# A change to a kernel

A Trainium2 kernel in raw Bass. Each change is traced through the code before it is run; then its result is given, and at the end why.

## The inputs

From the reference program:

~~~python
D_MODEL = 1024
BATCH = 1
SEQ = 1024
DEPTH = 1
DEC_BATCH = 8
DEC_SEQ = 4
PAST_LEN = 8192
PAGE_SIZE = 128
HEAD_DIM = 128
MIX_WIDTH = D_MODEL // 2
N_HEADS = MIX_WIDTH // HEAD_DIM
N_BRANCH = 3
CONV_W = 4
D_FF = 4 * D_MODEL
CHUNK = 64
EPS = 1e-6
_SPLIT_SIZES = [MIX_WIDTH] * 4 + [N_HEADS] * 2 \
    + [MIX_WIDTH] * 4 + [N_HEADS] * 2 \
    + [MIX_WIDTH] * 4 \
    + [D_MODEL] * N_BRANCH
IN_COLS = sum(_SPLIT_SIZES)
kernel_name = "hybrid_mlstm_gdn_hgrn2_decode_step"
_drawn_inputs = setup_inputs
def setup_inputs(seed: int = 0) -> dict:
    key = jax.random.key(seed)
    ks = iter(jax.random.split(key, 32))
    def nrm(shape, s):
        return jax.random.normal(next(ks), shape, jnp.float32) * s
    W, H, Dh, D = MIX_WIDTH, N_HEADS, HEAD_DIM, D_MODEL
    dt = jnp.exp(jax.random.uniform(next(ks), (DEPTH, H), jnp.float32, math.log(1e-3), math.log(1e-1)))
    inp = {}
    inp['x_prompt'] = nrm((BATCH, SEQ, D), 1.0)
    inp['x_sample'] = nrm((DEC_BATCH, DEC_SEQ, D), 1.0)
    inp['state_mlstm_C'] = nrm((DEPTH, DEC_BATCH, H, Dh, Dh), 0.3)
    inp['state_mlstm_n'] = nrm((DEPTH, DEC_BATCH, H, Dh), 0.3)
    inp['state_mlstm_m'] = nrm((DEPTH, DEC_BATCH, H), 1.0)
    inp['state_gdn_S'] = nrm((DEPTH, DEC_BATCH, H, Dh, Dh), 0.3)
    inp['state_gdn_conv'] = nrm((DEPTH, DEC_BATCH, CONV_W - 1, 3 * W), 1.0)
    inp['state_hgrn_S'] = nrm((DEPTH, DEC_BATCH, H, Dh, Dh), 0.5)
    inp['norm1_w'] = 1.0 + nrm((DEPTH, D), 0.1)
    inp['w_in'] = nrm((DEPTH, D, IN_COLS), D ** -0.5)
    inp['ml_i_bias'] = nrm((DEPTH, H), 0.1)
    inp['ml_f_bias'] = jnp.linspace(3.0, 6.0, H, dtype=jnp.float32) + nrm((DEPTH, H), 0.1)
    inp['ml_norm_w'] = 1.0 + nrm((DEPTH, W), 0.1)
    inp['gd_conv_w'] = nrm((DEPTH, CONV_W, 3 * W), 0.5)
    inp['gd_A_log'] = jnp.log(jax.random.uniform(next(ks), (DEPTH, H), jnp.float32, 1.0, 16.0))
    inp['gd_dt_bias'] = dt + jnp.log(-jnp.expm1(-dt))
    inp['gd_norm_w'] = 1.0 + nrm((DEPTH, Dh), 0.1)
    inp['hg_lb_logits'] = nrm((DEPTH, W), 0.5)
    inp['hg_norm_w'] = 1.0 + nrm((DEPTH, W), 0.1)
    inp['w_branch'] = nrm((DEPTH, N_BRANCH, W, D), W ** -0.5)
    inp['w_out'] = nrm((DEPTH, D, D), D ** -0.5)
    inp['norm2_w'] = 1.0 + nrm((DEPTH, D), 0.1)
    inp['w_up'] = nrm((DEPTH, D, D_FF), D ** -0.5)
    inp['w_down'] = nrm((DEPTH, D_FF, D), 0.5 * D_FF ** -0.5)
    inp['final_norm_w'] = 1.0 + nrm((D,), 0.1)
    return inp
def setup_inputs(seed=0):
    import zlib
    import numpy as np
    out = dict(_drawn_inputs(seed))
    spreads = {}
    factors = {}
    for name, (base, spread) in spreads.items():
        noise = np.random.default_rng([zlib.crc32(name.encode()), seed]).standard_normal(out[name].shape)
        drawn = base * np.exp(spread * noise) if base else spread * noise
        out[name] = __import__('jax').numpy.asarray(drawn.astype(out[name].dtype))
    for name, factor in factors.items():
        out[name] = (out[name] * factor).astype(out[name].dtype)
    return out
~~~

## The kernel

This version passes the check below. Parts that the changes do not touch are left out, as marked.

~~~python
import math
from collections import namedtuple
from contextlib import ExitStack
import numpy as np
import concourse.bass as bass
from concourse import mybir
ALU = mybir.AluOpType
ACT = mybir.ActivationFunctionType
F32 = mybir.dt.float32
F32R = mybir.dt.float32r
P = 128
D_MODEL = 1024
SEQ = 1024
DEC_BATCH = 8
DEC_SEQ = 4
NS = DEC_BATCH * DEC_SEQ
T = SEQ + NS
# ... lines 18 to 22 left out
D_FF = 4 * D_MODEL
EPS = 1e-6
KT = D_MODEL // P
CH = 128
NCH = SEQ // CH
RP = H * NCH
TG = 3
GN = T // TG
NPIECE = 3
# ... lines 32 to 44 left out
OUT0 = MERGE0 + 24
FFN0 = OUT0 + KT
FB = 8
FT = D_FF // P // FB
# ... lines 49 to 54 left out
PC_N1, PC_N2, PC_NF, PC_MLN, PC_GDN, PC_HGN, PC_LB, PC_CONV = 0, 8, 16, 24, 28, 29, 33, 37
PC_ALL = PC_CONV + CONV_W * 12
CC_ID, CC_ONE, CC_NEGP, CC_NEGS, CC_LEV, CC_SEGP, CC_SEGS, CC_IND = 0, 128, 256, 384, 416, 1312, 1824, 1952
# ... lines 58 to 61 left out
def lin(const, step, i):
    return i * step + const
class Steps:
    def __init__(self, sem, names, credit=0):
        self.sem, self.names, self.credit, self.at = sem, names, credit, 0
    def step(self, name):
        assert self.names[self.at % len(self.names)] == name, (name, self.names[self.at % len(self.names)])
        self.at += 1
        return self.sem, 1
    def after(self, name, n=0, ahead=0):
        return self.sem, lin(self.names.index(name) + 1 + self.credit + len(self.names) * ahead, len(self.names), n)
    def all_of(self, n):
        return self.sem, lin(self.credit, len(self.names), n)
class Tile:
    def __init__(self, base, step=0, i=0):
        self.base, self.stride, self.i = base, step, i
    def next(self, k=1):
        return Tile(self.base + k, self.stride, self.i)
    @property
    def slot(self):
        return self.base % 2
    def number(self, times=1, plus=0):
        return lin(self.base * times + plus, self.stride * times, self.i)
    def uses(self, plus=0):
        return lin(self.base // 2 + plus, self.stride // 2, self.i)
    def bank(self, g):
        return (TG * self.base + g) % 2
    def bank_uses(self, g, plus=0):
        return lin((TG * self.base + g) // 2 + plus, TG * self.stride // 2, self.i)
def build(nc, xT, w_proj, w_half, w_full, par, con, rowpar, segrow, m0, conv0, st_ml, st_mn, st_gd, st_hg,
          yT, p_C, p_n, p_m, p_S, p_conv, p_H, s_C, s_n, s_m, s_S, s_conv, s_H):
    proj = nc.dram_tensor("proj", (NPROJ, P, T), F32, kind="Internal").ap()
# ... lines 94 to 96 left out
    yd = nc.dram_tensor("yd", (12, P, T), F32, kind="Internal").ap()
    with ExitStack() as ctx:
        def sb(name, shape, dt=F32):
# ... lines 100 to 106 stand in the diff
        cst = sb("cst", [P, CC_ALL])
        prm = sb("prm", [P, PC_ALL])
        tok = sb("tok", [P, 5, NCH + 1, H])
        tokc = sb("tokc", [P, 5, H])
        lbt = sb("lbt", [P, 7, H])
        ident, ones = cst[:, CC_ID:CC_ID + P], cst[:, CC_ONE:CC_ONE + P]
        arena_of = {}
        def arena(stack, name, shape, dt=F32):
# ... lines 115 to 125 stand in the diff
            r_row = arena(a, "r_row", [RP + H, 7, CH])
            r_tokens = arena(a, "r_tok", [RP + H, 3, CH])
# ... lines 128 to 141 left out
            r_tok = {TOK_W: r_tokens[:, 0, :], TOK_EWS: r_tokens[:, 1, :], TOK_KD: r_tokens[:, 2, :], TOK_BETA: r_row[:, ROW_BETA, :],
                     TOK_NG: r_in[:, 3, :]}
# ... lines 144 to 149 stand in the diff
            u_o = arena(a, "u_o", [P, 2, T])
# ... lines 151 to 156 stand in the diff
            g_k = arena(a, "g_k", [P, N4])
            g_lf = arena(a, "g_lf", [P, N4])
# ... lines 159 to 175 left out
            g_bks = [g_x[:, 0:N4], g_dq[:, N4:2 * N4]]
            g_rrs = [g_rl, g_m[:, N4 // 2:N4 // 2 + CH]]
# ... lines 178 to 183 stand in the diff
            d_lt = arena(a, "d_lt", [P, N4])
            d_tt = arena(a, "d_tt", [P, N4])
# ... lines 186 to 193 left out
            arena(a, "d_gap1", [P, 10 * T + 64 - 9728 - N4])
# ... lines 195 to 214 left out
            arena(a, "d_gap2", [P, STATES_AT - (10 * T + 64 + 14 * N4 + 8 + 13 * C4s + 24)])
            d_Ss = arena(a, "d_Ss", [P, DEC_BATCH, H, HD])
            sx_lt, sx_tt, sx_at, sx_t, sx_x, sx_zs, sx_mt = [arena(a, f"sx_{n}", [P, C4s]) for n in ("lt", "tt", "at", "t", "x", "zs", "mt")]
            sx_vn, sx_vb, sx_kd = [arena(a, f"sx_{n}", [P, N4]) for n in ("vn", "vb", "kd")]
            GdBufs = namedtuple("GdBufs", "qk v z ze pb bc de db lt tt at t x zs mt vn vb kd r tokc")
# ... lines 220 to 225 stand in the diff
            b_l = arena(a, "b_l", [P, NCH, H, 32])
            b_e = arena(a, "b_e", [P, NCH, H, 32])
            b_u = arena(a, "b_u", [P, 256])
            arena(a, "b_gap1", [P, 17800 - 12672 - 256])
# ... lines 230 to 242 stand in the diff
            mx_h = arena(a, "mx_h", [P, 4 * H * NS])
            mx_bc = arena(a, "mx_bc", [P, 3 * H * NS])
# ... lines 245 to 248 left out
            m_Ns = arena(a, "m_Ns", [P, DEC_BATCH, H])
            m_vx = arena(a, "m_vx", [NS, 2 * DEC_BATCH * HD])
# ... lines 251 to 256 stand in the diff
            e_a = arena(a, "e_a", [P, T])
            e_b = arena(a, "e_b", [P, T])
# ... lines 259 to 264 stand in the diff
        x_ld = [sem(f"x_ld{k}") for k in range(KT)]
        w_loaded = [sem(f"w_loaded{s}") for s in range(2)]
        w_hi_made, w_lo_made, groups_done = sem("w_hi_made"), sem("w_lo_made"), sem("groups_done")
        bank_free = [sem(f"bank_free{b}") for b in range(2)]
        evacuated = sem("evacuated")
        stage_stored = [sem(f"stage_stored{s}") for s in range(2)]
        def steps(name, names, credit=0):
            return Steps(sem(name), names.split(), credit)
        def load_w(sp, t, src, kt=KT):
            if not (isinstance(t.i, int) and t.base < 2):
                sp.wait_ge(w_lo_made, t.number(plus=-1))
            sp.dma_start(w_raw[:, t.slot, 0:kt * P], src).then_inc(w_loaded[t.slot], 16)
        def load_f(sp, t, src, kt=KT):
            buf, loaded, _ = raw(t)
            sp.wait_ge(w_lo_made, t.number(plus=-2))
            sp.dma_start(buf[:, 0:kt * P], src).then_inc(loaded, 16)
# ... lines 281 to 287 stand in the diff
                act.wait_ge(groups_done, t.number(TG, -TG))
            buf, loaded, value = raw(t)
            act.wait_ge(loaded, value)
            nc.scalar.activation(w_hi[t.slot][:, 0:kt, :], buf[:, 0:kt * P].rearrange("p (k m) -> p k m", m=P),
                                 ACT.Copy).then_inc(w_hi_made, 1)
        def make_lo(pool, t, kt=KT):
            pool.wait_ge(w_hi_made, t.number(plus=1))
            nc.gpsimd.tensor_tensor(w_lo[t.slot][:, 0:kt, :], raw(t)[0][:, 0:kt * P].rearrange("p (k m) -> p k m", m=P),
                                    w_hi[t.slot][:, 0:kt, :].bitcast(F32), ALU.subtract).then_inc(w_lo_made, 1)
        def dense(pe, t, g, third, kt=KT, src=None, before=None, pieces=NPIECE):
            hi, lo = src or (xn_hi, xn_lo)
            b = t.bank(g)
            ks = range(kt) if third is None else range(kt * third // pieces, kt * (third + 1) // pieces)
            if ks[0] == 0:
                if g == 0:
                    pe.wait_ge(w_lo_made, t.number(plus=1))
                pe.wait_ge(bank_free[b], t.bank_uses(g, 1))
            cols = slice(g * GN, (g + 1) * GN)
            for k in ks:
                if before is not None:
                    before(g, k)
                last = None
                for n, (w, x) in enumerate(((w_hi, hi), (w_hi, lo), (w_lo, hi))):
                    last = nc.tensor.matmul(D[b][:, 0:GN], w[t.slot][:, k, :], x[:, k, cols],
                                            start=(k == 0 and n == 0), stop=(k == kt - 1 and n == 2))
                if k == kt - 1:
                    last.then_inc(groups_done, 1)
# ... lines 315 to 317 left out
        def evac_proj(act, t, g):
# ... lines 319 to 321 left out
            if g == 0 and not (isinstance(t.i, int) and t.base < 2):
                act.wait_ge(stage_stored[t.slot], lin(16 * stage_uses(t.base, t.slot), 8 * t.stride, t.i))
            act.wait_ge(groups_done, t.number(TG, g + 1))
            nc.scalar.activation(stage[:, t.slot, g * GN:(g + 1) * GN], D[t.bank(g)][:, 0:GN],
                                 ACT.Copy).then_inc(bank_free[t.bank(g)], 1)
            if g == TG - 1:
                act.wait_ge(bank_free[t.bank(2)], t.bank_uses(2, 2))
                act.wait_ge(bank_free[t.bank(1)], t.bank_uses(1, 2))
                at = GZ_TILE + 1 + t.base - LAST_Z if isinstance(t.i, int) and LAST_Z <= t.base < GD0 else t.number()
                act.dma_start(proj[at], stage[:, t.slot, :]).then_inc(stage_stored[t.slot], 16)
# ... lines 332 to 352 left out
        def conv_landed(eng, c):
            t = Tile(CONV0 + c)
            eng.wait_ge(bank_free[t.bank(TG - 1)], t.bank_uses(TG - 1, 2))
        def evac_conv(act, t, g):
            c = t.base - CONV0
            buf = conv_in(c)
# ... lines 359 to 362 left out
            bank = D[t.bank(g)]
# ... lines 364 to 379 left out
        def conv_post(kind, eng, op, c):
# ... lines 381 to 383 left out
            def cols(g):
# ... lines 385 to 644 left out
        def after_chunks(eng, n, of, out=None):
# ... lines 646 to 677 left out
        def hgrn_prep(kind, eng, n, ahead, part, sample):
# ... lines 679 to 780 left out
            if kind == "pool":
# ... lines 782 to 791 left out
                if part == 1:
# ... lines 793 to 803 left out
                    if sample:
                        g4 = "p (g c) -> p g c"
                        last = g_b[:, 0:C4].rearrange(g4, c=DEC_SEQ)[:, :, DEC_SEQ - 1:DEC_SEQ]
# ... lines 807 to 821 left out
        def hgrn(kind, eng, n, slot, sample, with_next=False):
# ... lines 823 to 1056 left out
        def rows(kind, eng, slot):
            last = CH - 1
# ... lines 1059 to 1070 left out
            if kind == "dve":
# ... lines 1072 to 1124 left out
                def ends(x):
# ... lines 1126 to 1254 left out
        def gdn(kind, eng, n, slot, sample, with_next=False, between=None):
# ... lines 1256 to 1633 left out
        def mlstm(kind, eng, n, slot, sample):
# ... lines 1635 to 1672 left out
            UB, ELW, EM = (hn(r_bc, k * C4) for k in range(3))
            if kind == "dve":
# ... lines 1675 to 1702 left out
                eng.tensor_tensor(tk(m_kt), tk(M[4]), tokc[0:N, TOK_EWS, :].unsqueeze(2).to_broadcast([N, H, HD]), ALU.mult).then_inc(*dve_.step("kt"))
# ... lines 1704 to 1717 left out
                if sample:
                    ends = r_bc[:, C4:2 * C4].rearrange("p (h b c) -> p b h c", b=DEC_BATCH, c=DEC_SEQ)[:, :, :, DEC_SEQ - 1]
# ... lines 1720 to 1727 left out
                else:
                    last = ELW[:, :, N - 1:N]
# ... lines 1730 to 1800 left out
            if kind == "pe":
# ... lines 1802 to 1815 left out
                i.then_inc(*pe_.step("kt"))
                slot()
                eng.wait_ge(*dve_.after("kt", n))
# ... lines 1819 to 1848 left out
                else:
# ... lines 1850 to 1852 left out
                    for h in range(H):
                        i = eng.matmul(M[0][:, h:h + 1], tk(m_kt, h), ones[:, 0:1], start=True, stop=True)
# ... lines 1855 to 1857 left out
                i = eng.matmul(M[4][:, 0:C4], ones, m_sq[:, 0:C4], start=True, stop=True)
# ... lines 1859 to 1867 left out
                    slot()
        sums = " ".join(f"q{k}" for k in range(KT))
# ... lines 1870 to 1880 stand in the diff
                if kind == "act":
                    eng.wait_ge(*dve_.after(f"a{k - 2}"))
                    for g in range(TG):
                        cols = slice(g * GN, (g + 1) * GN)
                        ready(eng, k, (g,))
                        eng.activation(sqs[k % 2][:, cols], x[:, k, cols], ACT.Square).then_inc(*act_.step(f"q{k}{g}"))
                return
            if kind == "act":
                ready(eng, k)
                if k >= 2:
                    eng.wait_ge(*dve_.after(f"a{k - 2}"))
                eng.activation(sqs[k % 2], x[:, k, :], ACT.Square).then_inc(*act_.step(f"q{k}"))
            if kind == "dve":
                eng.wait_ge(*act_.after(f"q{k}"))
                if k == 0:
                    eng.tensor_copy(total, sqs[0]).then_inc(*dve_.step("a0"))
                else:
                    eng.wait_ge(*dve_.after(f"a{k - 1}"))
                    eng.tensor_tensor(total, total, sqs[k % 2], ALU.add).then_inc(*dve_.step(f"a{k}"))
        def norm_scale(kind, eng, which, x, total, rs, tmp, col, groups=range(TG)):
            act_, dve_, pe_ = nm_act[which], nm_dve[which], nm_pe[which]
            def cols(g):
                return slice(g * GN, (g + 1) * GN)
            def piece(i):
                return tmp[i % 2][:, cols(i // 2 % TG)]
            if kind == "act":
                for g in range(TG):
                    eng.wait_ge(*pe_.after(f"s{g}"))
                    eng.activation(rs[:, cols(g)], M[g][:, 0:GN], ACT.Ln, bias=EPS, scale=1.0 / D_MODEL).then_inc(*act_.step(f"l{g}"))
                    eng.wait_ge(*act_.after(f"l{g}"))
                    eng.activation(rs[:, cols(g)], rs[:, cols(g)], ACT.Exp, scale=-0.5).then_inc(*act_.step(f"r{g}"))
                for i, (g, k) in enumerate(PIECES if which != "3" else ()):
                    eng.wait_ge(*dve_.after(f"s{i}"))
                    eng.activation(xn_hi[:, k, cols(g)], piece(i), ACT.Copy).then_inc(*act_.step(f"h{i}"))
            if kind == "dve" and which == "3":
                for g, k in PIECES:
                    if k == 0:
                        eng.wait_ge(*act_.after(f"r{g}"))
                    eng.scalar_tensor_tensor(x[:, k, cols(g)], x[:, k, cols(g)], prm[:, col + k:col + k + 1], rs[:, cols(g)], ALU.mult, ALU.mult).then_inc(*dve_.step(f"s{g}{k}"))
            elif kind == "dve":
                def low(i):
                    g, k = PIECES[i]
                    eng.wait_ge(*act_.after(f"h{i}"))
                    eng.tensor_tensor(xn_lo[:, k, cols(g)], piece(i), xn_hi[:, k, cols(g)].bitcast(F32), ALU.subtract).then_inc(*dve_.step(f"l{i}"))
                for i, (g, k) in enumerate(PIECES):
                    if k == 0:
                        eng.wait_ge(*act_.after(f"r{g}"))
                    if i >= 6:
                        eng.wait_ge(*dve_.after(f"l{i - 6}"))
                    eng.scalar_tensor_tensor(piece(i), x[:, k, cols(g)], prm[:, col + k:col + k + 1], rs[:, cols(g)], ALU.mult, ALU.mult).then_inc(*dve_.step(f"s{i}"))
                    if i:
                        low(i - 1)
                low(TG * KT - 1)
            if kind == "pe" and which == "3":
                eng.wait_ge(*dve_.after(f"a{KT - 2}"))
                for g in groups:
                    eng.matmul(M[g][:, 0:GN], ones, total[:, cols(g)], start=True, stop=False)
                    eng.wait_ge(*act_.after(f"q{KT - 1}{g}"))
                    eng.matmul(M[g][:, 0:GN], ones, tmp[1][:, cols(g)], start=False, stop=True).then_inc(*pe_.step(f"s{g}"))
            elif kind == "pe":
                eng.wait_ge(*dve_.after(f"a{KT - 1}"))
                for g in range(TG):
# ... lines 1943 to 1948 stand in the diff
        resid_ld = [sem(f"resid_ld{s}") for s in range(3)]
        f_loaded = [sem(f"f_loaded{s}") for s in range(3)]
        y_high, y_low = sem("y_high"), sem("y_low")
        gate_ld = [sem(f"gate_ld{s}") for s in range(2)]
        gate_sig, merged = sem("gate_sig"), sem("merged")
        mg_hi, mg_lo = sem("mg_hi"), sem("mg_lo")
        f_relu, f_sq, f_hi, f_lo, f_acc = sem("f_relu"), sem("f_sq"), sem("f_hi"), sem("f_lo"), sem("f_acc")
# ... lines 1956 to 1958 left out
        ybuf = [e_a[:, :], e_b[:, :]] + [e_3[:, k, :] for k in range(3)]
        def split_y(kind, eng, j):
            b, k, buf = ORDER[j // 4], j % 4, j % 5
            if kind == "sp":
# ... lines 1963 to 1968 left out
                if j >= 5:
                    eng.wait_ge(y_low, j - 4)
                eng.dma_start(ybuf[buf], yd[4 * b + k]).then_inc(y_ld[buf], 16)
            if kind == ("dve" if j < 4 else "act"):
                if j == 4 or j == 8:
                    eng.wait_ge(groups_done, TG * (NPROJ if j == 4 else MERGE0 + KT))
                eng.wait_ge(y_ld[buf], 16 * (j // 5 + 1))
                if j < 4:
                    eng.tensor_copy(Y_AT[b][0][:, k, :], ybuf[buf]).then_inc(y_high, 1)
                else:
                    eng.activation(Y_AT[b][0][:, k, :], ybuf[buf], ACT.Copy).then_inc(y_high, 1)
            if kind == "dve":
                eng.wait_ge(y_high, j + 1)
                eng.tensor_tensor(Y_AT[b][1][:, k, :], ybuf[buf], Y_AT[b][0][:, k, :].bitcast(F32), ALU.subtract).then_inc(y_low, 1)
        def split_merged(kind, eng, d):
            if kind == "act":
                eng.wait_ge(groups_done, TG * (MERGE0 + 16))
                eng.wait_ge(merged, TG * (16 + d + 1))
                eng.activation(xn_hi[:, d, :], acc[:, d, :], ACT.Copy).then_inc(mg_hi, 1)
            if kind == "dve":
                eng.wait_ge(mg_hi, d + 1)
                eng.tensor_tensor(xn_lo[:, d, :], acc[:, d, :], xn_hi[:, d, :].bitcast(F32), ALU.subtract).then_inc(mg_lo, 1)
        def merge_all(kind, eng):
# ... lines 1992 to 1995 left out
            for j0 in range(0, 24, 2):
# ... lines 1997 to 2007 left out
                if kind == "pe" and j0 % KT == 0:
                    eng.wait_ge(y_low, 4 * (j0 // KT + 1))
# ... lines 2010 to 2017 left out
        def merge_pair(kind, eng, j0, i=0, next_kt=4):
            nb = j0 // KT
            b = ORDER[nb]
            for s in range(2):
# ... lines 2022 to 2024 left out
                if kind == "gates":
                    if j0:
                        eng.wait_ge(merged, lin(TG * (j0 + s - 1), 2 * TG, i))
                    eng.dma_start(stage[:, s, :], proj[lin(GATE_TILE + KT * b + j0 % KT + s, 2, i)], ).then_inc(gate_ld[s], 16)
                if kind == "act":
                    make_hi(eng, t.next(), next_kt if s == 1 else 4)
                    eng.wait_ge(gate_ld[s], lin(16 * (j0 // 2 + 1), 16, i))
                    eng.activation(stage[:, s, :], stage[:, s, :], ACT.Sigmoid).then_inc(gate_sig, 1)
# ... lines 2033 to 2037 left out
                if kind == "dve":
                    eng.wait_ge(gate_sig, lin(j0 + s + 1, 2, i))
                    for g in range(TG):
                        cols = slice(g * GN, (g + 1) * GN)
                        eng.wait_ge(groups_done, t.number(TG, g + 1))
                        if nb == 0:
                            if j0 + s + g == 0:
                                eng.wait_ge(states_out, 16 * 3)
                            eng.tensor_tensor(acc[:, j0 % KT + s, cols], D[t.bank(g)][:, 0:GN], stage[:, s, cols], ALU.mult).then_inc(bank_free[t.bank(g)], 1)
                            eng.wait_ge(bank_free[t.bank(g)], t.bank_uses(g, 2))
                            eng.sem_inc(merged, 1)
                            continue
                        eng.tensor_tensor(e_c[:, cols], D[t.bank(g)][:, 0:GN], stage[:, s, cols], ALU.mult).then_inc(bank_free[t.bank(g)], 1)
                        eng.wait_ge(bank_free[t.bank(g)], t.bank_uses(g, 2))
                        if j0 + s + g:
                            eng.wait_ge(merged, lin(TG * (j0 + s) + g, 2 * TG, i))
                        a = acc[:, bass.ds(d, 1), cols].squeeze(1)
                        eng.tensor_tensor(a, a, e_c[:, cols], ALU.add).then_inc(merged, 1)
        def read_out(eng, t, groups=range(TG)):
            for g in groups:
                eng.wait_ge(bank_free[t.bank(g)], t.bank_uses(g, 2))
# ... lines 2059 to 2072 stand in the diff
            if kind == "pe":
                for g in range(TG):
                    dense(eng, t, g, None, before=(lambda g, k: eng.wait_ge(mg_lo, k + 1)) if d == 0 else None)
            if kind == "dve":
                eng.wait_ge(resid_ld[d % 3], 16 * (d // 3 + 1))
# ... lines 2078 to 2089 stand in the diff
                more = not (last and m == FT + KT - 1)
                blk_groups = TG * FT
                if kind == "sp":
                    if m < FT:
                        load_f(eng, t, w_full[lin(KT + m, FT, i)])
                    else:
                        load_f(eng, t, w_half[lin(24 + m - FT, KT, i)], FT)
                if kind == "pool" and more:
                    make_lo(eng, t.next(), nkt)
                if kind == "act" and more:
                    make_hi(eng, t.next(), nkt)
# ... lines 2101 to 2143 stand in the diff
            return x.rearrange("b h k v -> k (b h) v")
        def flat_bh(x):
# ... lines 2146 to 2158 left out
        def mix_program(kind, eng):
            f = Filler(kind, eng, Tile(0), SEG_ROW, 1)
            f.before = lambda g, k: eng.wait_ge(*normed("1", g)) if k == 0 else None
# ... lines 2162 to 2236 left out
        def _(sp):
# ... lines 2238 to 2329 left out
            out(of_state(s_C), flat_bh(m_Cs), states_out)
            stored_all(sp, NPROJ)
# ... lines 2332 to 2339 stand in the diff
                if k % 2:
                    cols = slice(g * GN, (g + 1) * GN)
                    sp.wait_ge(*nm_dve["3"].after(f"s{g}{k}"))
                    sp.dma_start(yT[k - 1:k + 1, :, cols].rearrange("k p t -> p k t"), acc[:, k - 1:k + 1, cols]).then_inc(y_st, 16)
            sp.wait_ge(y_st, 16 * TG * KT // 2)
        @block.gpsimd
        def _(pool):
# ... lines 2347 to 2359 left out
            with pool.Fori(0, FB - 1) as i:
                ffn_block("pool", pool, i, False)
            ffn_block("pool", pool, FB - 1, True)
        @block.scalar
        def _(act):
            for b in range(2):
                act.sem_inc(bank_free[b], 1)
            act.preload_act_table_set("natural_log_exp_and_others")
            act.wait_ge(*lb_dve.after("d"))
            act.activation(lbt[:, 1, :], lbt[:, 0, :], ACT.Exp).then_inc(*lb_act.step("e"))
            act.wait_ge(*lb_dve.after("om"))
            act.activation(lbt[:, 6, :], lbt[:, 5, :], ACT.Ln).then_inc(*lb_act.step("ln"))
            for k in range(KT):
                if k == KT - 2:
                    make_hi(act, Tile(0))
                norm_sum("act", act, "1", xin, (nsq[:, :], ntmp[:, :]), stage[:, 0, :], k, lambda e, k: e.wait_ge(x_ld[k], 16))
            norm_scale("act", act, "1", xin, stage[:, 0, :], nrs[:, :], (nsq[:, :], ntmp[:, :]), PC_N1)
            mix_program("act", act)
            merge_all("act", act)
# ... lines 2379 to 2389 stand in the diff
            logits = prm[:, PC_LB:PC_LB + H]
            dve.tensor_tensor(lbt[:, 0, :], logits, logits, ALU.subtract).then_inc(*lb_dve.step("d"))
# ... lines 2392 to 2396 left out
            dve.tensor_tensor(lbt[:, 4, :], lbt[:, 3, :], lbt[:, 3, :], ALU.subtract).then_inc(*lb_dve.step("lb"))
# ... lines 2398 to 2401 left out
            for k in range(KT):
                norm_sum("dve", dve, "1", xin, (nsq[:, :], ntmp[:, :]), stage[:, 0, :], k)
            norm_scale("dve", dve, "1", xin, stage[:, 0, :], nrs[:, :], (nsq[:, :], ntmp[:, :]), PC_N1)
            mix_program("dve", dve)
# ... lines 2406 to 2417 stand in the diff
            norm_scale("pe", pe, "1", xin, stage[:, 0, :], None, None, PC_N1)
            mix_program("pe", pe)
# ... lines 2420 to 2430 stand in the diff
    c = np.zeros((P, CC_ALL), np.float32)
    c[:, CC_ID:CC_ID + P] = s == t
# ... lines 2433 to 2517 left out
~~~

## The check

Each version is built for the chip and then run in the instruction-level simulator with its race detector on. The run must end, and the outputs must be finite and agree with the reference within bounds. A version can fail by a data race, a semaphore race, a deadlock, NaN or inf, wrong values, a read of memory that it has not written, or a refusal by the build. The simulator fills memory that was never written with NaN and refuses most reads of bytes that still belong to an earlier tile.

## Change 1, to the kernel above

~~~diff
--- before.py
+++ after.py
@@ -100,7 +100,6 @@
             return ctx.enter_context(nc.sbuf_tensor(name, shape, dt))
         def sem(name):
             return ctx.enter_context(nc.semaphore(name))
-        xn_hi, xn_lo = sb("xn_hi", [P, KT, T], F32R), sb("xn_lo", [P, KT, T], F32R)
         w_raw = sb("w_raw", [P, 2, KT * P])
         w_hi, w_lo = [sb(f"w_hi{s}", [P, KT, P], F32R) for s in range(2)], [sb(f"w_lo{s}", [P, KT, P], F32R) for s in range(2)]
         stage = sb("stage", [P, 2, T])
@@ -115,11 +114,13 @@
             arena_of[name] = stack.enter_context(nc.sbuf_tensor(name, shape, dt))
             return arena_of[name]
         with ExitStack() as a:
+            xn_hi, xn_lo = arena(a, "xn_hi", [P, KT, T], F32R), arena(a, "xn_lo", [P, KT, T], F32R)
             xin = arena(a, "xin", [P, KT, T])
             nsq = arena(a, "nsq", [P, T])
             ntmp = arena(a, "ntmp", [P, T])
             nrs = arena(a, "nrs", [P, T])
         with ExitStack() as a:
+            arena(a, "xn_gap1", [P, 2 * KT * T])
             arena(a, "r_gap", [P, 13184])
             r_in = arena(a, "r_in", [RP + H, 4, CH])
             r_a = arena(a, "r_a", [RP + H, 3, CH])
@@ -144,6 +145,7 @@
         N4 = H * CH
         STATES_AT = 19712
         with ExitStack() as a:
+            arena(a, "xn_gap2", [P, 2 * KT * T])
             u_x = arena(a, "u_x", [P, 2, CONV_LEN])
             arena(a, "u_gap", [P, 4 * T - 2 * CONV_LEN])
             u_e = arena(a, "u_e", [P, 2, CONV_LEN])
@@ -151,6 +153,7 @@
             u_q = arena(a, "u_q", [P, T])
             u_r = arena(a, "u_r", [P, T])
         with ExitStack() as a:
+            arena(a, "xn_gap3", [P, 2 * KT * T])
             g_x = arena(a, "g_x", [P, 3 * N4])
             g_sg = arena(a, "g_sg", [P, 3 * N4])
             g_sl = arena(a, "g_sl", [P, 2 * N4])
@@ -178,6 +181,7 @@
             g_long = [[g_lg[:, m * N4:(m + 1) * N4] for m in range(6)],
                       [g_x[:, 0:N4], g_sg[:, N4 // 4:N4], g_k, g_lf, g_b, g_x[:, N4:2 * N4]]]
         with ExitStack() as a:
+            arena(a, "xn_gap4", [P, 2 * KT * T])
             d_mt = arena(a, "d_mt", [P, 2 * N4])
             d_at = arena(a, "d_at", [P, N4])
             arena(a, "d_gap0", [P, 4 * N4])
@@ -220,6 +224,7 @@
             gd_bufs = [GdBufs(d_qk, d_v, d_z, d_ze, d_pb, d_bc, d_de, d_db, d_lt, d_tt, d_at, d_t, d_x, d_zs, d_mt, d_lt, d_vb, d_kd, d_r, tokc),
                        GdBufs(sx_qk, sx_v, sx_z, sx_ze, sx_pb, sx_bc, sx_de, sx_db, sx_lt, sx_tt, sx_at, sx_t, sx_x, sx_zs, sx_mt, sx_vn, sx_vb, sx_kd, sx_r, sx_tokc)]
         with ExitStack() as a:
+            arena(a, "xn_gap5", [P, 2 * KT * T])
             arena(a, "b_gap", [P, 2 * CONV_LEN])
             b_t = arena(a, "b_t", [P, 32, 32])
             arena(a, "b_gap0", [P, 10624 - 2 * CONV_LEN - 1024])
@@ -230,13 +235,16 @@
             b_tt = arena(a, "b_tt", [P, 32, 32])
             b_a = arena(a, "b_a", [P, 32, 32])
         with ExitStack() as a:
+            arena(a, "xn_gap6", [P, 2 * KT * T])
             arena(a, "t_gap", [P, 27648 - 2 * N4 - 32])
             d_t0 = arena(a, "d_t0", [P, N4])
             d_tt0 = arena(a, "d_tt0", [P, N4])
         with ExitStack() as a:
+            arena(a, "xn_gap7", [P, 2 * KT * T])
             arena(a, "dx_gap", [P, 15104])
             d_vx = arena(a, "d_vx", [P, 2 * DEC_BATCH * HD])
         with ExitStack() as a:
+            arena(a, "xn_gap8", [P, 2 * KT * T])
             m_ks, m_e, m_pt, m_so, m_gw, m_qw, m_vt, m_kt, m_dn, m_rd, m_h, m_sq, m_y, m_C, m_qn = [
                 arena(a, f"m_{n}", [P, N4]) for n in ("ks", "e", "pt", "so", "gw", "qw", "vt", "kt", "dn", "rd", "h", "sq", "y", "C", "qn")]
             m_in = arena(a, "m_in", [P, 4 * N4])
@@ -251,6 +259,7 @@
             arena(a, "m_gap2", [P, STATES_AT - 17200])
             m_Cs = arena(a, "m_Cs", [P, DEC_BATCH, H, HD])
         with ExitStack() as a:
+            arena(a, "xn_gap9", [P, 2 * KT * T])
             acc = arena(a, "acc", [P, KT, T])
             y_hi = arena(a, "y_hi", [P, 4, T], F32R)
             y_lo = arena(a, "y_lo", [P, 4, T], F32R)
@@ -259,6 +268,20 @@
             e_c = arena(a, "e_c", [P, T])
             arena(a, "e_gap", [P, STATES_AT + DEC_BATCH * H * HD - 19 * T])
             e_3 = arena(a, "e_3", [P, 3, T])
+        with ExitStack() as a:
+            h_hi = arena(a, "h_hi", [P, FT, T], F32R)
+            h_lo = arena(a, "h_lo", [P, FT, T], F32R)
+            FU = [arena(a, f"f_u{n}", [P, T]) for n in range(2)]
+            FV = [arena(a, f"f_v{n}", [P, T]) for n in range(2)]
+            SQ3 = [arena(a, f"f_q{n}", [P, T])[:, :] for n in range(2)]
+            SUM3 = arena(a, "f_sum", [P, T])[:, :]
+            RS2 = arena(a, "f_rs", [P, T])[:, :]
+            arena(a, "z_gap", [P, KT, T])
+            z_hi = arena(a, "z_hi", [P, KT, T], F32R)
+            z_lo = arena(a, "z_lo", [P, KT, T], F32R)
+            z_sum = arena(a, "z_sum", [P, T])
+            f_w = arena(a, "f_w", [P, KT * P])
+        RS3 = stage[:, 0, :]
         D = [ctx.enter_context(nc.psum_tensor(f"D{i}", [P, 512], F32)) for i in range(2)]
         M = [ctx.enter_context(nc.psum_tensor(f"M{i}", [P, 512], F32)) for i in range(6)]
         const_ld, masks_ld = sem("const_ld"), sem("masks_ld")
@@ -281,7 +304,8 @@
         def raw(t):
             if t.base >= FFN0:
                 s, use = (t.base - FFN0) % 3, (t.base - FFN0) // 3
-                return e_3[:, s, 0:KT * P], f_loaded[s], lin(16 * (use + 1), 16 * t.stride // 3, t.i)
+                buf = f_w[:, :] if s == 0 else w_raw[:, (FFN0 + s) % 2, :]
+                return buf, f_loaded[s], lin(16 * (use + 1), 16 * t.stride // 3, t.i)
             return w_raw[:, t.slot, :], w_loaded[t.slot], lin(16 * (t.base // 2 + 1), 8 * t.stride, t.i)
         def make_hi(act, t, kt=KT):
             if not (isinstance(t.i, int) and t.base < 2):
@@ -1870,11 +1894,11 @@
         ends = " ".join(f"q{k}" for k in range(KT - 1)) + " " + " ".join(f"q{KT - 1}{g}" for g in range(TG))
         roots = " ".join(f"l{g} r{g}" for g in range(TG))
         PIECES = [(g, k) for g in range(TG) for k in range(KT)]
-        nm_act = {w: steps(f"nm{w}_act", f"{ends if w == '3' else sums} {roots}" + ("" if w == "3" else " " + " ".join(f"h{i}" for i in range(TG * KT)))) for w in "123"}
+        nm_act = {w: steps(f"nm{w}_act", f"{ends if w == '3' else sums} {roots}" + ("" if w == "3" else " " + " ".join(f"h{i}" for i in range(TG * KT)))) for w in "13"}
         lows = "s0 " + " ".join(f"s{i + 1} l{i}" for i in range(TG * KT - 1)) + f" l{TG * KT - 1}"
         nm_dve = {w: steps(f"nm{w}_dve", " ".join(f"a{k}" for k in range(KT - (w == "3"))) + " "
-                           + (" ".join(f"s{g}{k}" for g, k in PIECES) if w == "3" else lows)) for w in "123"}
-        nm_pe = {w: steps(f"nm{w}_pe", " ".join(f"s{g}" for g in range(TG))) for w in "123"}
+                           + (" ".join(f"s{g}{k}" for g, k in PIECES) if w == "3" else lows)) for w in "13"}
+        nm_pe = {w: steps(f"nm{w}_pe", " ".join(f"s{g}" for g in range(TG))) for w in "13"}
         def norm_sum(kind, eng, which, x, sqs, total, k, ready=None):
             act_, dve_ = nm_act[which], nm_dve[which]
             if which == "3" and k == KT - 1:
@@ -1943,6 +1967,53 @@
                     eng.matmul(M[g][:, 0:GN], ones, total[:, cols(g)], start=True, stop=True).then_inc(*pe_.step(f"s{g}"))
         def normed(which, g):
             return nm_dve[which].after(f"l{(g + 1) * KT - 1}")
+        n2_act = steps("n2_act", " ".join(f"q{k} h{k}" for k in range(KT - 1)) + " " + " ".join(f"h7{g} q7{g}" for g in range(TG)) + f" {roots}")
+        n2_dve = steps("n2_dve", " ".join(f"a{k} z{k}" for k in range(KT - 1)) + " " + " ".join(f"z7{g} a7{g}" for g in range(TG)))
+        n2_pe = steps("n2_pe", " ".join(f"s{g}" for g in range(TG)))
+        def up_input(kind, eng, k):
+            w2, sq = prm[:, PC_N2 + k:PC_N2 + k + 1], stage[:, k % 2, :]
+            if kind == "act":
+                read_out(eng, Tile(OUT0 + k), (1, 2))
+                if k >= 2:
+                    eng.wait_ge(*n2_dve.after(f"a{k - 2}"))
+                eng.activation(sq, acc[:, k, :], ACT.Square).then_inc(*n2_act.step(f"q{k}"))
+                eng.activation(z_hi[:, k, :], acc[:, k, :], ACT.Copy, scale=w2).then_inc(*n2_act.step(f"h{k}"))
+            if kind == "dve":
+                eng.wait_ge(*n2_act.after(f"q{k}"))
+                if k == 0:
+                    eng.tensor_copy(z_sum[:, :], sq).then_inc(*n2_dve.step("a0"))
+                else:
+                    eng.wait_ge(*n2_dve.after(f"a{k - 1}"))
+                    eng.tensor_tensor(z_sum[:, :], z_sum[:, :], sq, ALU.add).then_inc(*n2_dve.step(f"a{k}"))
+                eng.wait_ge(*n2_act.after(f"h{k}"))
+                eng.scalar_tensor_tensor(z_lo[:, k, :], acc[:, k, :], w2, z_hi[:, k, :].bitcast(F32), ALU.mult, ALU.subtract).then_inc(*n2_dve.step(f"z{k}"))
+        def up_input_end(kind, eng, g):
+            k, cols = KT - 1, slice(g * GN, (g + 1) * GN)
+            w2, sq = prm[:, PC_N2 + k:PC_N2 + k + 1], stage[:, k % 2, cols]
+            if kind == "act":
+                read_out(eng, Tile(OUT0 + k), (g,))
+                eng.activation(z_hi[:, k, cols], acc[:, k, cols], ACT.Copy, scale=w2).then_inc(*n2_act.step(f"h7{g}"))
+                if g == 0:
+                    eng.wait_ge(*n2_dve.after(f"a{k - 2}"))
+                eng.activation(sq, acc[:, k, cols], ACT.Square).then_inc(*n2_act.step(f"q7{g}"))
+            if kind == "dve":
+                eng.wait_ge(*n2_act.after(f"h7{g}"))
+                eng.scalar_tensor_tensor(z_lo[:, k, cols], acc[:, k, cols], w2, z_hi[:, k, cols].bitcast(F32), ALU.mult, ALU.subtract).then_inc(*n2_dve.step(f"z7{g}"))
+                eng.wait_ge(*n2_act.after(f"q7{g}"))
+                if g == 0:
+                    eng.wait_ge(*n2_dve.after(f"a{k - 1}"))
+                eng.tensor_tensor(z_sum[:, cols], z_sum[:, cols], sq, ALU.add).then_inc(*n2_dve.step(f"a7{g}"))
+        def up_scale(kind, eng):
+            for g in range(TG):
+                cols = slice(g * GN, (g + 1) * GN)
+                if kind == "pe":
+                    eng.wait_ge(*n2_dve.after(f"a7{g}"))
+                    eng.matmul(M[g][:, 0:GN], ones, z_sum[:, cols], start=True, stop=True).then_inc(*n2_pe.step(f"s{g}"))
+                if kind == "act":
+                    eng.wait_ge(*n2_pe.after(f"s{g}"))
+                    eng.activation(RS2[:, cols], M[g][:, 0:GN], ACT.Ln, bias=EPS, scale=1.0 / D_MODEL).then_inc(*n2_act.step(f"l{g}"))
+                    eng.wait_ge(*n2_act.after(f"l{g}"))
+                    eng.activation(RS2[:, cols], RS2[:, cols], ACT.Exp, scale=-0.5).then_inc(*n2_act.step(f"r{g}"))
         ORDER = [HG, GD, ML]
         Y_AT = {HG: (y_hi[:, :, :], y_lo[:, :, :]), GD: (xn_hi[:, 0:4, :], xn_lo[:, 0:4, :]), ML: (y_hi[:, :, :], y_lo[:, :, :])}
         y_ld = [sem(f"y_ld{s}") for s in range(5)]
@@ -2059,14 +2130,11 @@
         def out_proj(kind, eng, d):
             t = Tile(OUT0 + d)
             if kind == "sp":
-                if d >= 3:
-                    read_out(eng, Tile(OUT0 + d - 3), (1, 2))
-                else:
-                    eng.wait_ge(y_low, 12)
-                eng.dma_start(e_3[:, d % 3, :], xT[d]).then_inc(resid_ld[d % 3], 16)
+                eng.wait_ge(mg_lo, d + 1)
+                eng.dma_start(acc[:, d, :], xT[d]).then_inc(resid_ld[d % 3], 16)
                 if d + 2 < KT:
                     load_w(eng, Tile(OUT0 + d + 2), w_full[d + 2])
-            if kind == "act" and d < KT - 1:
+            if kind == "act":
                 make_hi(eng, t.next())
             if kind == "pool":
                 make_lo(eng, t.next())
@@ -2078,12 +2146,17 @@
                 for g in range(TG):
                     cols = slice(g * GN, (g + 1) * GN)
                     eng.wait_ge(groups_done, t.number(TG, g + 1))
-                    eng.tensor_tensor(acc[:, d, cols], D[t.bank(g)][:, 0:GN], e_3[:, d % 3, cols], ALU.add).then_inc(bank_free[t.bank(g)], 1)
-            for k in ([d - 1] if 0 < d else []) + ([d] if d == KT - 1 else []):
-                norm_sum(kind, eng, "2", acc, (e_a[:, :], e_b[:, :]), e_c[:, :], k, lambda e, k: read_out(e, Tile(OUT0 + k), (1, 2)))
+                    eng.tensor_tensor(acc[:, d, cols], D[t.bank(g)][:, 0:GN], acc[:, d, cols], ALU.add).then_inc(bank_free[t.bank(g)], 1)
+                    if d == KT - 1:
+                        if g == 0:
+                            up_input(kind, eng, d - 1)
+                        up_input_end(kind, eng, g)
+            if 0 < d and not (kind == "dve" and d == KT - 1):
+                up_input(kind, eng, d - 1)
             if kind == "act" and d == KT - 1:
-                make_hi(eng, t.next())
-        def ffn_block(kind, eng, i, last):
+                for g in range(TG):
+                    up_input_end(kind, eng, g)
+        def ffn_block(kind, eng, i, last, first=False):
             for m in range(FT + KT):
                 t = Tile(FFN0 + m, FT + KT, i) if not isinstance(i, int) else Tile(FFN0 + m + (FT + KT) * i)
                 kt, nkt = (KT, KT if m < FT - 1 else FT) if m < FT else (FT, FT if m < FT + KT - 1 else KT)
@@ -2101,43 +2174,44 @@
                 if kind == "pe":
                     for g in range(TG):
                         if m == 0:
-                            eng.wait_ge(*normed("2", g))
+                            eng.wait_ge(*n2_dve.after(f"z7{g}"))
                         if m == FT:
                             eng.wait_ge(f_lo, lin(blk_groups - TG + g + 3, blk_groups, i))
                         if g == TG - 1 and not more:
-                            norm_scale("pe", eng, "3", acc, e_c[:, :], None, (e_a[:, :], e_b[:, :]), PC_NF, (0,))
-                        dense(eng, t, g, None, kt, None if m < FT else (y_hi, y_lo))
-                if m == 0 and kind == "act":
-                    eng.wait_ge(*normed("2", TG - 1))
+                            norm_scale("pe", eng, "3", acc, SUM3, None, SQ3, PC_NF, (0,))
+                        dense(eng, t, g, None, kt, (z_hi, z_lo) if m < FT else (h_hi, h_lo))
+                        if first and m == g == 0:
+                            up_scale("pe", eng)
                 if m < FT and kind in ("act", "dve"):
                     for g in range(TG):
                         cols = slice(g * GN, (g + 1) * GN)
                         c = TG * m + g
-                        u, v = (e_a, e_b) if c % 2 == 0 else (e_c, stage[:, 0, :])
-                        u, v = u[:, cols], v[:, cols]
+                        u, v = FU[c % 2][:, cols], FV[c % 2][:, cols]
                         if kind == "act":
                             eng.wait_ge(f_lo, lin(c + 1, blk_groups, i))
-                            eng.wait_ge(groups_done, t.number(TG, g + 1))
-                            eng.activation(u, D[t.bank(g)][:, 0:GN], ACT.Relu).then_inc(bank_free[t.bank(g)], 1)
                             eng.wait_ge(bank_free[t.bank(g)], t.bank_uses(g, 2))
                             eng.activation(v, u, ACT.Square).then_inc(f_sq, 1)
                             eng.wait_ge(f_sq, lin(c + 1, blk_groups, i))
-                            eng.activation(y_hi[:, m, cols], v, ACT.Copy).then_inc(f_hi, 1)
+                            eng.activation(h_hi[:, m, cols], v, ACT.Copy).then_inc(f_hi, 1)
                         else:
+                            if m == 0:
+                                eng.wait_ge(*n2_act.after(f"r{g}"))
+                            eng.wait_ge(groups_done, t.number(TG, g + 1))
+                            eng.scalar_tensor_tensor(u, D[t.bank(g)][:, 0:GN], 0.0, RS2[:, cols], ALU.max, ALU.mult).then_inc(bank_free[t.bank(g)], 1)
                             eng.wait_ge(f_hi, lin(c + 1, blk_groups, i))
-                            eng.tensor_tensor(y_lo[:, m, cols], v, y_hi[:, m, cols].bitcast(F32), ALU.subtract).then_inc(f_lo, 1)
+                            eng.tensor_tensor(h_lo[:, m, cols], v, h_hi[:, m, cols].bitcast(F32), ALU.subtract).then_inc(f_lo, 1)
                 if m >= FT and kind == "dve":
                     for g in range(TG):
                         cols = slice(g * GN, (g + 1) * GN)
                         eng.wait_ge(groups_done, t.number(TG, g + 1))
                         eng.tensor_tensor(acc[:, m - FT, cols], acc[:, m - FT, cols], D[t.bank(g)][:, 0:GN], ALU.add).then_inc(bank_free[t.bank(g)], 1)
                         if g == 0 and not more:
-                            norm_sum(kind, eng, "3", acc, (e_a[:, :], e_b[:, :]), e_c[:, :], KT - 2)
+                            norm_sum(kind, eng, "3", acc, SQ3, SUM3, KT - 2)
                 if last and m >= FT and (kind == "act" or kind == "dve" and more):
                     if m == FT and kind == "act":
                         eng.wait_ge(f_lo, 2 + TG * FT * FB)
                     for k in ([m - FT - 1] if m > FT else []) + ([KT - 1] if m == FT + KT - 1 else []):
-                        norm_sum(kind, eng, "3", acc, (e_a[:, :], e_b[:, :]), e_c[:, :], k,
+                        norm_sum(kind, eng, "3", acc, SQ3, SUM3, k,
                                  lambda e, k, of=(1, 2): read_out(e, Tile(FFN0 + FT + k + (FT + KT) * i), of))
         ready, n_out = sem("ready"), sem("n_out")
         def of_state(x):
@@ -2332,8 +2406,6 @@
             merge_all("sp", sp)
             for d in range(KT):
                 out_proj("sp", sp, d)
-            for d in range(KT - 3, KT):
-                read_out(sp, Tile(OUT0 + d), (1, 2))
             with sp.Fori(0, FB) as i:
                 ffn_block("sp", sp, i, False)
             for g, k in PIECES:
@@ -2379,11 +2451,11 @@
             act.preload_act_table_set("natural_log_exp_and_others")
             for d in range(KT):
                 out_proj("act", act, d)
-            norm_scale("act", act, "2", acc, e_c[:, :], stage[:, 0, :], (e_a[:, :], e_b[:, :]), PC_N2)
+            up_scale("act", act)
             with act.Fori(0, FB - 1) as i:
                 ffn_block("act", act, i, False)
             ffn_block("act", act, FB - 1, True)
-            norm_scale("act", act, "3", acc, e_c[:, :], stage[:, 0, :], None, PC_NF)
+            norm_scale("act", act, "3", acc, SUM3, RS3, None, PC_NF)
         @block.vector
         def _(dve):
             dve.wait_ge(const_ld, 32)
@@ -2406,12 +2478,11 @@
             merge_all("dve", dve)
             for d in range(KT):
                 out_proj("dve", dve, d)
-            norm_scale("dve", dve, "2", acc, e_c[:, :], stage[:, 0, :], (e_a[:, :], e_b[:, :]), PC_N2)
             dve.sem_inc(f_lo, 2)
             with dve.Fori(0, FB - 1) as i:
                 ffn_block("dve", dve, i, False)
             ffn_block("dve", dve, FB - 1, True)
-            norm_scale("dve", dve, "3", acc, e_c[:, :], stage[:, 0, :], None, PC_NF)
+            norm_scale("dve", dve, "3", acc, SUM3, RS3, None, PC_NF)
         @block.tensor
         def _(pe):
             pe.wait_ge(const_ld, 32)
@@ -2420,11 +2491,11 @@
             merge_all("pe", pe)
             for d in range(KT):
                 out_proj("pe", pe, d)
-            norm_scale("pe", pe, "2", acc, e_c[:, :], None, None, PC_N2)
-            with pe.Fori(0, FB - 1) as i:
+            ffn_block("pe", pe, 0, False, True)
+            with pe.Fori(1, FB - 1) as i:
                 ffn_block("pe", pe, i, False)
             ffn_block("pe", pe, FB - 1, True)
-            norm_scale("pe", pe, "3", acc, e_c[:, :], None, (e_a[:, :], e_b[:, :]), PC_NF, (1, 2))
+            norm_scale("pe", pe, "3", acc, SUM3, None, SQ3, PC_NF, (1, 2))
 def constants():
     s, t = np.arange(P)[:, None], np.arange(P)[None, :]
     seq = np.arange(NS) // DEC_SEQ
~~~

### Trace

1. Hunks in order.
- xn_hi and xn_lo move from fixed tensors to the bottom of the arena. Nine gaps of 2·KT·T words shift the later arenas.
- A new last arena holds h_hi, h_lo, FU, FV, SQ3, SUM3, RS2, z_gap, z_hi, z_lo, z_sum and f_w. RS3 is stage[:, 0].
- raw(t) for FFN tiles uses f_w and the two w_raw slots instead of e_3.
- The nm semaphores drop "2". n2_act, n2_dve, n2_pe, up_input, up_input_end and up_scale are new.
- out_proj loads the residual into acc itself, after mg_lo. The wait on read_out(d-3) goes.
- ffn_block applies RS2 in the DVE evacuation; its PE inputs are z and h.
- The SP read_outs before the FFN loop go. norm_scale "2" goes on ACT, DVE and PE. PE peels block 0.

2. Space: T = 1056, so 16T = 16896 words. The new arena ends at 41T + 1024 = 44320 words. The t arena ends at 16896 + 27616 = 44512 words, which equals the old fixed xn plus that arena. The peak does not grow, so space is no question.

3. Placement, in words from the arena base. h_hi is 0..4T and h_lo 4T..8T (FT = 4). FU and FV take 8T..12T, SQ3 12T..14T, SUM3 14T and RS2 15T, all over xn_lo. z_gap is 16T..24T and matches acc. z_hi at 24T..32T covers y_hi and y_lo. z_lo at 32T..40T covers e_a, e_b, e_c, the old states and the start of e_3. z_sum is 42240..43296 and f_w 43296..44320, over e_3.

4. Can z_hi[0] overwrite y_hi while PE still reads it? ACT first runs `read_out(eng, Tile(OUT0 + k), (1, 2))`, which needs evacuated OUT0 groups. The Trainium skill states that matmuls complete in program order, so the merge matmuls are finished. For z_lo over m_Cs, DVE passed `eng.wait_ge(states_out, 16 * 3)` before its first acc write. Both overlays are ordered.

5. Is RS2 (xn_lo[7]) written while out_proj still reads xn_lo? ACT waits for n2_pe s0, and that matmul follows PE's first FFN group, itself behind all OUT tiles. FU is written after FFN groups_done, and h_hi later still. These hold too.

6. Operands: `eng.scalar_tensor_tensor(u, D..., 0.0, RS2[:, cols], ALU.max, ALU.mult)` has one PSUM input and one SBUF input on VectorE, and an SBUF output. It is legal. In value, relu(x)·r equals relu(x·r) for r > 0, and w2 stays in z. DVE waits `n2_act.after(f"r{g}")` before RS2 is read.

7. Deadlock in the peeled part? PE waits z70, runs group 0, then up_scale waits a70, a71, a72. ACT's up_input_end needs read_out of OUT0+7 only. DVE emits up_input(6) after evacuating group 0, then up_input_end(0). Group 2 of tile OUT0+7 needs group 0's evacuation, already issued. DVE's a70 waits q70, and q70 waits a5, earlier on DVE. n2_dve order is a6 z6 z70 a70 z71 a71 z72 a72, matching the names. No cycle appears.

8. Residual loads: `eng.wait_ge(mg_lo, d + 1)` precedes the DMA into acc[:, d]. DVE's subtract d waited mg_hi d+1, so both readers of acc[:, d] are done. The bytes are safe. The semaphore is another matter: resid_ld[1] takes DMAs 1, 4 and 7, and DVE waits 32 for d = 4. What keeps DMA 7 behind that wait?

9. The last load_w before DMA 7 is at d = 5, for OUT0+7. It waits w_lo_made ≥ OUT0+6, so tile OUT0+5 is made. Its make_hi waited groups_done 3·(OUT0+5) − 3, so PE has finished tiles through OUT0+3. That covers DVE's wait for d = 3, because group 2 there needs group 0 evacuated. It does not cover the wait for d = 4. At d = 6 no load_w runs, as 8 < 8 is false. mg_lo 8 is reached before out_proj. So DMA 7's increments are unordered with DVE's wait for 32, which DMA 4 should meet. The Trainium skill warns that two DMAs in flight on one semaphore can meet a wait jointly. DMAs 3 to 6 are covered by the earlier load_w waits, each reaching tile d−3. This is a possible semaphore fault; in ordinary timing DMA 4 has long landed.

10. Next, raw staging. `buf = f_w[:, :] if s == 0 else w_raw[:, (FFN0 + s) % 2, :]`. Tile FFN0 goes to f_w, FFN0+1 to w_raw slot (FFN0+1)%2, FFN0+2 to slot FFN0%2. Which tiles occupied these slots last? Before FFN0, raw gives `w_raw[:, t.slot, :]` with slot base%2. Tile OUT0+7 = FFN0−1 has slot (FFN0−1)%2 = (FFN0+1)%2. Tile FFN0−2 has slot FFN0%2. Parity of FFN0 does not matter.

11. load_f waits `sp.wait_ge(w_lo_made, t.number(plus=-2))`. make_lo of tile b brings the count to b+1, as dense's `t.number(plus=1)` shows. A wait for b−2 therefore means tiles up to b−3 are made.
- FFN0: count FFN0−2, buffer f_w, whose old e_3 data was consumed before the merge ended. Fine.
- FFN0+1: count FFN0−1, so tiles through FFN0−2 are made. The slot holds FFN0−1, which is not covered.
- FFN0+2: count FFN0, so FFN0−1 is made; the slot held FFN0−2. Fine.
- FFN0+3 onward: period three, 12 divides by 3, each buffer last held b−3. Fine, also across Fori trips.

12. Does any other line hold SP back for FFN0+1? The old read_outs of OUT0+5..7 before the loop would have, and they are removed. SP's last out_proj waits are mg_lo 7 and 8, already met. So the DMA is issued once tile OUT0+6 has its low part. make_hi of OUT0+7 waits groups_done 3·(OUT0+7) − 3, meaning tile OUT0+5 finished on PE. make_lo(OUT0+6) needs only tile OUT0+4 finished. The overwrite thus tends to start about one PE tile before ACT's `activation(w_hi..., buf...)` reads the slot, and before GpSimd's subtract. Even the DMA that loaded OUT0+7 is not awaited by SP. Write against read, and write against write, are unordered on w_raw.

13. The consequence without a detector would be w_full OUT0+7 replaced by the second up-projection tile, hence wrong values. With the detector on, the race is met at that access.

14. Weighing: the unordered pair on w_raw is structural, present on every run, and in ordinary timing really overlaps. The resid_ld[1] overlap of step 9 comes slightly earlier in the program but depends on how strictly an in-flight pair is judged. The forecast is a data race: the DMA for FFN0+1 into w_raw slot (FFN0+1)%2 against the readers of tile OUT0+7, with the semaphore fault second.

Verdict before the run: it fails with a data race (chance of passing: 5 in 100).

### Result

The version failed with a semaphore race.

~~~text
SemaphoreRace: SP (I-986) increments semaphore 214:resid_ld1 from 32 to 48 and is not ordered after DVE (I-5241)'s wait for it >= 32, which can be met by SP (I-976) (incremented it to 32) and also by this update: on hardware the wait may pass after either.
~~~

## Trying a fix

Step 9 found this fault. The message's SP I-976 is residual DMA 4, I-986 is DMA 7, and DVE I-5241 is the wait for 32 on `resid_ld[1]`. SP must see tile OUT0+d-3 evacuated before reusing the semaphore. Steps 11 and 12's `w_raw` overlap is mended too.

~~~diff
--- before.py
+++ after.py
@@ -305,5 +305,5 @@
             if t.base >= FFN0:
                 s, use = (t.base - FFN0) % 3, (t.base - FFN0) // 3
-                buf = f_w[:, :] if s == 0 else w_raw[:, (FFN0 + s) % 2, :]
+                buf = f_w[:, :] if s == 0 else w_raw[:, (FFN0 + s + 1) % 2, :]
                 return buf, f_loaded[s], lin(16 * (use + 1), 16 * t.stride // 3, t.i)
             return w_raw[:, t.slot, :], w_loaded[t.slot], lin(16 * (t.base // 2 + 1), 8 * t.stride, t.i)
@@ -2131,4 +2131,6 @@
             t = Tile(OUT0 + d)
             if kind == "sp":
+                if d >= 3:
+                    read_out(eng, Tile(OUT0 + d - 3), (1, 2))
                 eng.wait_ge(mg_lo, d + 1)
                 eng.dma_start(acc[:, d, :], xT[d]).then_inc(resid_ld[d % 3], 16)
~~~

The evacuation of tile OUT0+d-3 follows DVE's wait on the same semaphore, so each reuse becomes ordered. The wait asks for no tile that lacks its weights. With the two slots swapped, FFN0+1 replaces FFN0-2 and FFN0+2 replaces FFN0-1, both covered by the counts in `load_f`. No space or semaphore is added. The main risk is a fault in the new arena overlays or FFN handshakes that the early stop hid. Chance of passing: 84 in 100.

The patched version passed the check.

The run confirms that both hunks together pass the check; neither was run alone, and no chip was used. `read_out` cures the semaphore fault by ordering load 7 after DVE's wait. "SP must see tile OUT0+d-3 evacuated" is too strong: it is enough that load 7 comes after DVE's wait, or after load 4's increments, and step 9 shows loads 3 to 6 already covered. The patch therefore over-orders, restoring a removed wait and giving up some freedom to issue residual loads early.

## Why change 1 failed

The message reports an update that can also meet a wait and is not ordered after it. Such an update is safe when it is ordered after that wait, or after the increments that the wait counts. Here SP waits on no value of `resid_ld[1]` and on nothing that follows DVE's wait for 32, so load 7 has neither order. In the passing kernel `read_out(eng, Tile(OUT0 + d - 3), (1, 2))` supplied that order for the last residual load.

The slot swap follows a second rule: a load into a staging slot must be ordered after the reads of the slot's last tile. After change 1 the only thing that can give `load_f` this order is the count that it awaits.

A chip could be harmed by the first fault. The Trainium skill's DMA page says that early engine completions of a second DMA can fill the count before the first has landed. DVE would then add stale `acc[:, 4]`. The window is narrow, because load 4 is issued well before load 7 (not run).

The trace in hindsight. Steps 8 and 9 reached the exact fault. Step 14 then ranked it second because it "depends on how strictly an in-flight pair is judged". That was assumed: the message reports a missing order, and says nothing of both DMAs having to be in flight.

Step 14 also granted that the place comes earlier in the program. SP issues load 7 in `out_proj` before any `load_f`, so step 13's claim that the race is met at the w_raw access did not hold for this run.

Two smaller slips did not decide the run. Step 3 puts `f_w` over `e_3`, and step 11 speaks only of old `e_3` data there, but `e_3` ends at word 43872, so the last 448 words of `f_w` lie past it, over the old `d_t0` and `d_tt0`. Step 7's "needs read_out of OUT0+7 only" leaves out ACT's wait for a5, which the same step names later.

The w_raw fault of steps 10 to 12 holds on recount, but the failing run stopped before reporting it. The patched version removes it: `(FFN0 + s + 1) % 2` sends FFN0+1 to the slot of FFN0−2, and FFN0+2, whose load waits for a count of FFN0, to the slot of FFN0−1.

To carry over. When a change removes a wait that paced DMAs sharing rotating semaphores, check for each reuse, the last trips included, that the later DMA is ordered after the consumer's wait on the earlier value, or after the increments which that wait counts. Rank an unordered reuse by how early the run meets it, even if the earlier DMA would normally have landed.
